# A change to a kernel

A Trainium2 kernel in Tile. Each change is traced through the code before it is run; then its result is given, and at the end why.

## The inputs

From the reference program:

~~~python
D_MODEL = 1024
BATCH = 1
SEQ = 1024
DEPTH = 2
CHUNK = 64
N_META = 16
EPS = 1e-6
GLA_HEADS = 4
GLA_DV = D_MODEL // 2 // GLA_HEADS
GLA_DK = GLA_DV // 2
GLA_LOWRANK = 16
GLA_TAU = 16.0
FOX_DH = 64
FOX_HEADS = D_MODEL // 2 // FOX_DH
Q_BLOCK = 128
FORGET_BIAS_INIT = 4.0
D_FF = 128 * (-(-8 * D_MODEL // (3 * 128)))
CONV_W = 3
GLA_WIDTH = GLA_HEADS * GLA_DV
FOX_WIDTH = FOX_HEADS * FOX_DH
MIX_WIDTH = GLA_WIDTH + FOX_WIDTH
IN_SIZES = (GLA_HEADS * GLA_DK, GLA_HEADS * GLA_DK, GLA_WIDTH, GLA_WIDTH, GLA_LOWRANK,
            FOX_WIDTH, FOX_WIDTH, FOX_WIDTH, FOX_HEADS)
N_IN = sum(IN_SIZES)
kernel_name = "hymba_style_gla_fox_convffn_streaming"
_drawn_inputs = setup_inputs
def setup_inputs(seed: int = 0) -> dict:
    key = jax.random.key(seed)
    ks = jax.random.split(key, 16)
    def nrm(k, shape, scale):
        return jax.random.normal(k, shape, jnp.float32) * scale
    return {
        'x': nrm(ks[0], (BATCH, SEQ, D_MODEL), 1.0),
        'meta_tokens': nrm(ks[1], (N_META, D_MODEL), 1.0),
        'attn_norm': 1.0 + nrm(ks[2], (DEPTH, D_MODEL), 0.02),
        'w_in': nrm(ks[3], (DEPTH, D_MODEL, N_IN), D_MODEL ** -0.5),
        'w_alpha_up': nrm(ks[4], (DEPTH, GLA_LOWRANK, GLA_HEADS * GLA_DK), GLA_LOWRANK ** -0.5),
        'b_alpha': nrm(ks[5], (DEPTH, GLA_HEADS * GLA_DK), 0.1),
        'b_forget': FORGET_BIAS_INIT + nrm(ks[6], (DEPTH, FOX_HEADS), 0.5),
        'gla_norm': 1.0 + nrm(ks[7], (DEPTH, GLA_WIDTH), 0.02),
        'fox_norm': 1.0 + nrm(ks[8], (DEPTH, FOX_WIDTH), 0.02),
        'w_out': nrm(ks[9], (DEPTH, MIX_WIDTH, D_MODEL), MIX_WIDTH ** -0.5),
        'ffn_norm': 1.0 + nrm(ks[10], (DEPTH, D_MODEL), 0.02),
        'w_up': nrm(ks[11], (DEPTH, D_MODEL, 2 * D_FF), D_MODEL ** -0.5),
        'conv_w': nrm(ks[12], (DEPTH, CONV_W, 2 * D_FF), CONV_W ** -0.5),
        'conv_b': nrm(ks[13], (DEPTH, 2 * D_FF), 0.02),
        'w_down': nrm(ks[14], (DEPTH, D_FF, D_MODEL), D_FF ** -0.5),
        'final_norm': 1.0 + nrm(ks[15], (D_MODEL,), 0.02),
    }
def setup_inputs(seed=0):
    import zlib
    import numpy as np
    out = dict(_drawn_inputs(seed))
    spreads = {}
    factors = {'gla_norm': 5.837,
     'fox_norm': 3.224,
     'ffn_norm': 3.241,
     'conv_b': 3.03,
     'final_norm': 2.872}
    for name, (base, spread) in spreads.items():
        noise = np.random.default_rng([zlib.crc32(name.encode()), seed]).standard_normal(out[name].shape)
        drawn = base * np.exp(spread * noise) if base else spread * noise
        out[name] = __import__('jax').numpy.asarray(drawn.astype(out[name].dtype))
    for name, factor in factors.items():
        out[name] = (out[name] * factor).astype(out[name].dtype)
    return out
~~~

## The kernel

This version passes the check below. Parts that the changes do not touch are left out, as marked.

~~~python
from contextlib import ExitStack
import numpy as np
import concourse.bass as bass
import concourse.tile as tile
from concourse import mybir
from concourse._compat import with_exitstack
from concourse.masks import make_identity
F32 = mybir.dt.float32
F32R = mybir.dt.float32r
BF16 = mybir.dt.bfloat16
AF = mybir.ActivationFunctionType
ALU = mybir.AluOpType
# ... lines 13 to 17 left out
DEPTH = 2
META = 16
T = META + SEQ
KD = D // 128
# ... lines 22 to 24 left out
CH = [(0, 400), (400, 384), (784, 256)]
# ... lines 26 to 29 left out
CH_FOX = [(0, 344), (344, 348), (692, 348)]
SCORES = [(0, 460), (460, 464), (924, 116)]
P_BUFS = 5
NSLOT = 33
M_GK, M_GQ, M_GV, M_GR, M_REM, M_FQ, M_FK, M_FV, M_WO, M_UP = 0, 2, 4, 8, 12, 13, 17, 21, 25, 33
N_M = M_UP + 2 * NFF
# ... lines 36 to 44 left out
class Slots:
# ... lines 46 to 55 left out
    def get(self, dtype, name, shape=(128, T), first=()):
        id = next((i for i in self.free if i in first), None) or next(i for i in self.free if i not in self.lent)
# ... lines 58 to 61 left out
    def put(self, *slots):
        for s in slots:
            self.free.append(s.id)
class Slot:
    def __init__(self, t, id):
        self.t, self.id = t, id
# ... lines 68 to 75 left out
class Work:
    def __init__(self):
        self.q, self.left, self.boxes, self.debt = [], 0.0, [], 0.0
    def after(self, box):
        i = self.boxes.index(box) + 1
        return self.boxes[i] if i < len(self.boxes) else None
    def add(self, gen, cost):
        self.q.append(gen)
        self.left += cost
    def run(self, us):
        us += self.debt
        while us > 0 and self.q:
            try:
                c = next(self.q[0])
                us -= c
                self.left -= c
# ... lines 92 to 94 left out
    def drain(self):
        self.run(1e9)
        self.debt = 0.0
def mm_us(n):
    return max(n / 2400.0, 0.107) + 0.0025
class Kern:
    def __init__(self, ctx, tc, hT0, wm, wd, vec, wau, out):
        self.tc, self.nc, self.ctx = tc, tc.nc, ctx
        self.hT0, self.wm, self.wd, self.wau_d, self.out = hT0, wm, wd, wau, out
# ... lines 104 to 117 left out
        self.slots = Slots()
        self.slots.add(ctx.enter_context(tc.tile_pool(name="slots", bufs=1)), NSLOT, "s")
        dp = ctx.enter_context(tc.tile_pool(name="dr", bufs=1, space=DRAM))
        self.hd = [dp.tile([128, T], F32, name=f"hd{k}") for k in range(KD)]
        self.mixd = [dp.tile([128, T], F32, name=f"mixd{k}") for k in range(KD)]
# ... lines 123 to 128 left out
    def v(self, lyr, off, i=0, rows=slice(None)):
        o = lyr * NV + off + i
        return self.vec[rows, o:o + 1]
    def weights(self, src, slots=None, keep=None):
# ... lines 133 to 135 left out
        if slots:
            HI, LO = slots
        for k0 in range(0, nk, 4):
# ... lines 139 to 141 left out
            if slots:
                hi, lo = HI[:, k0:k0 + 4, :], LO[:, k0:k0 + 4, :]
            elif keep:
# ... lines 145 to 151 left out
            for k in range(n):
                parts.append((hi[:, k, :], lo[:, k, :]))
# ... lines 154 to 166 left out
    def stream(self, tiles):
        ahead = None
        for i, (src, f) in enumerate(tiles):
            w = ahead if ahead is not None else self.weights(src)
            ahead = self.weights(tiles[i + 1][0]) if i + 1 < len(tiles) else None
            f(w)
    def mm3(self, ps, w, x, c0, n, first, last, more=False):
        nc = self.nc
        (wh, wl), (xh, xl) = w, x
        nc.tensor.matmul(ps, wh, xh[:, c0:c0 + n], start=first, stop=False, skip_group_check=more)
# ... lines 177 to 182 left out
    def unit(self, pp, box, src, ks, xs, c0, n, evac, before=None):
        if "w" not in box:
            box["w"] = self.weights(src, box["slots"])
        if before:
            before()
        if not box.get("ahead"):
            box["ahead"] = True
            nxt = box["work"].after(box)
            if nxt is not None and "w" not in nxt:
                nxt["w"] = self.weights(nxt["src"], nxt["slots"])
        w = box["w"]
# ... lines 194 to 201 left out
    def add_tile(self, work, pp, src, xs, chunks, evac, ks=range(KD), w=None, before=None, slots=None):
        box = {"src": src, "work": work, "slots": slots}
        if w is not None:
            box["w"] = w
        work.boxes.append(box)
        for j, (c0, n) in enumerate(chunks):
            work.add(self.unit(pp, box, src, ks, xs, c0, n, evac, (before or {}).get(j)), len(ks) * 3 * mm_us(n))
# ... lines 209 to 215 left out
        for (c0, n), ps in zip(chunks, pss):
            evac(ps[:, :n], c0, n)
    def rsqrt(self, out, v, y0, a, pin=False, scale=1.0):
# ... lines 219 to 225 left out
        nc.vector.scalar_tensor_tensor(out=a, in0=y0, scalar=-0.5 * scale, in1=y0, op0=ALU.mult, op1=ALU.mult)
        nc.vector.tensor_tensor(out=a, in0=a, in1=v, op=ALU.mult)
        nc.vector.scalar_tensor_tensor(out=out, in0=a, scalar=1.5, in1=y0, op0=ALU.add, op1=ALU.mult)
    def norm_begin(self, tp, gain):
        s = self.slots
        return {"x": [(s.get(F32R, f"xh{k}"), s.get(F32R, f"xl{k}")) for k in range(KD)],
                "r": s.get(F32, "r"), "gain": gain, "tp": tp, "done": set(), "fed": set()}
    def norm_feed(self, nm, k, h, c0, n, add=None):
        self.norm_split(nm, k, h, c0, n)
        self.norm_square(nm, h, c0, n, add)
    def norm_split(self, nm, k, h, c0, n):
        nc = self.nc
        if nm["gain"] is not None:
            xh, xl = nm["x"][k]
            nc.scalar.mul(xh[:, c0:c0 + n], h, nm["gain"](k))
            nc.vector.scalar_tensor_tensor(out=xl[:, c0:c0 + n], in0=h, scalar=nm["gain"](k),
                                           in1=xh[:, c0:c0 + n].bitcast(F32), op0=ALU.mult, op1=ALU.subtract)
    def norm_square(self, nm, h, c0, n, add=None):
        nc = self.nc
        first = c0 not in nm["fed"]
        nm["fed"].add(c0)
        acc = nm["r"][:, c0:c0 + n]
        if first:
# ... lines 249 to 253 left out
    def norm_scale(self, nm, pp, c0, n, tag="mm"):
        nc = self.nc
        r = nm["r"][:, c0:c0 + n]
        if c0 not in nm["done"]:
# ... lines 258 to 267 left out
            nc.vector.tensor_scalar(out=vv[:, :n], in0=ps[:, :n], scalar1=1.0 / D, scalar2=EPS,
                                    op0=ALU.mult, op1=ALU.add)
            self.rsqrt(r, vv[:, :n], y0[:, :n], a[:, :n], nm.pop("pin", False))
        return r
    def split(self, hi, lo, src, scale=None):
        nc = self.nc
        if scale is None:
            nc.scalar.copy(hi, src)
            nc.vector.tensor_tensor(out=lo, in0=src, in1=hi.bitcast(F32), op=ALU.subtract)
        else:
            nc.scalar.mul(hi, src, scale)
            nc.vector.scalar_tensor_tensor(out=lo, in0=src, scalar=scale, in1=hi.bitcast(F32),
                                           op0=ALU.mult, op1=ALU.subtract)
    def log_sigmoid(self, dst, tmp, x, b, one):
# ... lines 282 to 285 left out
        nc.vector.tensor_scalar(out=dst, in0=x, scalar1=b, scalar2=0.0, op0=ALU.add, op1=ALU.min)
        nc.vector.tensor_tensor(out=dst, in0=dst, in1=tmp, op=ALU.subtract)
    def head(self, tiles, pp, nm, feed):
        s = self.slots
# ... lines 290 to 295 left out
        for j, (c0, n) in enumerate(CH):
            for t, (src, evac) in enumerate(tiles):
                if j == 0:
                    pair = [s.get(F32R, "wl", (128, KD, 128)) for _ in range(2)] if t else None
                    held += pair or []
                    if t == 0:
                        w.append(feed["w"] if feed else self.narrow_weights(src))
                    else:
                        w.append(self.weights(src, pair))
# ... lines 305 to 309 left out
                if feed and t == 2 and j + 1 < len(CH):
# ... lines 311 to 327 left out
                waiting.append((evac, ps, c0, n))
# ... lines 329 to 335 left out
    def gla_products(self, lyr, p, gp, pp, nm, g):
        nc = self.nc
        s = self.slots
# ... lines 339 to 343 left out
        def ev_k(ps, c0, n):
            nc.vector.tensor_tensor(out=gk[:, c0:c0 + n], in0=ps, in1=rs(c0, n), op=ALU.mult)
            if c0 + n == T:
                self.later.append(lambda: self.gla_decay(lyr, p, gp, pp, g))
        def ev_q(ps, c0, n):
            nc.vector.scalar_tensor_tensor(out=gq[:, c0:c0 + n], in0=ps, scalar=0.125, in1=rs(c0, n),
                                           op0=ALU.mult, op1=ALU.mult)
        def ev_v(hh):
            def ev(ps, c0, n):
                vt = gp.tile([128, 400], F32, tag="vt", name="vt", bufs=3)
                nc.vector.tensor_tensor(out=vt[:, :n], in0=ps, in1=rs(c0, n), op=ALU.mult)
                self.later.append(lambda: self.to_natural(pp, vt, c0, n, self.gv_store(g["gv"][hh], gvm, hh)))
            return ev
        W = lambda m: self.wm[lyr, m]
# ... lines 358 to 366 left out
    def to_natural(self, pp, src, c0, n, store):
        nc = self.nc
        t0, t1 = CTILES[[c for c, _ in CH].index(c0)]
# ... lines 370 to 379 left out
    def gla_decay(self, lyr, p, gp, pp, g):
# ... lines 381 to 384 left out
        for c0, n in CH:
# ... lines 386 to 389 left out
        nc.vector.tensor_tensor_scan(out=A[:], data0=self.reset[:], data1=B[:], initial=0.0,
                                     op0=ALU.mult, op1=ALU.add)
# ... lines 392 to 400 left out
        nc.vector.tensor_tensor(out=gk[:, :T], in0=gk[:, :T], in1=B[:], op=ALU.mult)
    def gla_steps(self, lyr, p, gp, pp, g, fill):
# ... lines 403 to 406 left out
        for (c0, n), (t0, t1) in zip([(0, META), (META, 384)] + CH[1:], [(0, 1), (1, 4)] + CTILES[1:]):
# ... lines 408 to 420 left out
            for j, r0, r1, c in chunks:
# ... lines 422 to 424 left out
                us.append(u)
# ... lines 426 to 431 left out
            for u, (j, r0, r1, c) in zip(us, chunks):
                Sn = gp.tile([128, 128], F32, tag="St", name="St", bufs=8)
                if c is None:
                    nc.vector.tensor_copy(Sn[:], u)
                else:
                    nc.vector.scalar_tensor_tensor(out=Sn[:], in0=S[:], scalar=dec[:, c:c + 1],
                                                   in1=u, op0=ALU.mult, op1=ALU.add)
                S = Sn
                Ss.append(Sn)
# ... lines 441 to 447 left out
            for hh in range(2):
# ... lines 449 to 453 left out
                nc.vector.tensor_scalar(out=vv[:rows, :nt], in0=vv[:rows, :nt], scalar1=1.0 / 128,
                                        scalar2=EPS, op0=ALU.mult, op1=ALU.add)
# ... lines 456 to 459 left out
                nc.vector.tensor_tensor(out=on[:rows, :nt, :], in0=ps,
                                        in1=y0.unsqueeze(2).to_broadcast([rows, nt, 128]), op=ALU.mult)
                ons.append(on)
            fill(3.0)
            for hh in range(2):
# ... lines 465 to 467 left out
                og = gp.tile([128, 384], F32, tag="og", name="og", bufs=2)
                nc.scalar.mul(og[:, :n], tr[:].rearrange("p a b -> p (a b)")[:, :n],
                              self.v(lyr, V_GN, 2 * p + hh))
                nc.gpsimd.dma_start(self.ogd[2 * p + hh][:, c0:c0 + n], og[:, :n])
            fill(0.7)
        self.slots.put(gk, gq, *gv)
    def fox_products(self, lyr, p, work, sp, pp, nm, q, w=None):
        nc = self.nc
        s = self.slots
        xs = nm["x"]
        rs = lambda c0, n: nm["r"][:, c0:c0 + n]
        q["qA"] = qA = [s.get(F32R, f"qA{e}") for e in range(2)]
        q["kA"] = kA = [s.get(F32R, f"kA{e}") for e in range(2)]
        q["kL"] = kL = [s.get(F32R, f"kL{e}", first=s.lent) for e in range(2)]
        q["V"] = V = [s.get(F32R, f"V{e}", (128, 8, 2, 64)) for e in range(2)]
        q["Vm"] = Vm = self.vmp.tile([FT, 2, 2, 64], F32R, tag="Vm", name="Vm", bufs=2)
        lo, hi = slice(0, 64), slice(64, 128)
        def ev_q(ps, c0, n):
            cs = slice(c0, c0 + n)
            t = sp.tile([128, 400 if self.vt_bufs == 3 else 348], F32, tag="vt", name="qt", bufs=self.vt_bufs)[:, :n]
            nc.vector.scalar_tensor_tensor(out=t, in0=ps, scalar=-0.125, in1=rs(c0, n),
                                           op0=ALU.mult, op1=ALU.mult)
            for e, (own, oth) in enumerate(((lo, hi), (hi, lo))):
                nc.scalar.copy(qA[e][own, cs], t[own])
                nc.gpsimd.tensor_tensor(out=qA[e][oth, cs], in0=t[own], in1=qA[e][own, cs].bitcast(F32),
                                        op=ALU.subtract)
        def ev_k(ps, c0, n):
            cs = slice(c0, c0 + n)
            t = sp.tile([128, 400 if self.vt_bufs == 3 else 348], F32, tag="vt", name="kt", bufs=self.vt_bufs)[:, :n]
            nc.vector.tensor_tensor(out=t, in0=ps, in1=rs(c0, n), op=ALU.mult)
            nc.scalar.copy(kA[0][:, cs], t)
            nc.gpsimd.tensor_tensor(out=kL[0][:, cs], in0=t, in1=kA[0][:, cs].bitcast(F32), op=ALU.subtract)
            if c0 + n == T:
                for k in (kA, kL):
                    for to, x, own in ((k[1], hi, hi), (k[1], lo, hi), (k[0], hi, lo)):
                        nc.sync.dma_start(to[x, :T].bitcast(F32), k[0][own, :T].bitcast(F32))
        def natural(vt, c0, n):
            t0 = 3 * [c for c, _ in CH_FOX].index(c0)
            tr = pp.tile([128, 4, 128], F32, tag="tr", name="tr")
            for j in range(3):
                o = self.start_of(t0 + j) - c0
                nc.tensor.transpose(tr[:FT, j, :], vt[:, o:o + FT], self.ident[:])
            nt = min(3, NT - 1 - t0)
            for e in range(2):
                d = slice(64 * e, 64 * e + 64)
                self.split(V[e][:FT, t0:t0 + nt, 0, :], V[e][:FT, t0:t0 + nt, 1, :], tr[:FT, :nt, d])
                if nt < 3:
                    self.split(Vm[:, e, 0, :], Vm[:, e, 1, :], tr[:FT, 2, d])
        def ev_v(ps, c0, n):
            vt = sp.tile([128, 400 if self.vt_bufs == 3 else 348], F32, tag="vt", name="vt", bufs=self.vt_bufs)
            nc.vector.tensor_tensor(out=vt[:, :n], in0=ps, in1=rs(c0, n), op=ALU.mult)
            self.later.append(lambda: natural(vt, c0, n))
        for m, ev in ((M_FQ + p, ev_q), (M_FK + p, ev_k), (M_FV + p, ev_v)):
            self.add_tile(work, pp, self.wm[lyr, m], xs, CH_FOX, ev, w=w)
# ... lines 522 to 528 stand in the diff
            nc.sync.dma_start(og[:, :n], self.ogd[h][:, c0:c0 + n])
            e = ap.tile([128, 348], F32, tag="ge", name="ge", bufs=1)
            x = ap.tile([128, 348], F32, tag="vt", name="gx", bufs=self.vt_bufs)[:, :n]
            nc.vector.tensor_tensor(out=x, in0=ps, in1=nm["r"][:, c0:c0 + n], op=ALU.mult)
            e, og = e[:, :n], og[:, :n]
            y = ap.tile([128, 348], F32, tag="gy", name="gy", bufs=1)[:, :n]
            nc.vector.tensor_scalar(out=e, in0=x, scalar1=-87.0, scalar2=None, op0=ALU.max)
            nc.scalar.activation(e, e, AF.Exp, scale=-1.0)
            nc.scalar.activation(y, e, AF.Ln, bias=self.ones[:, 0:1])
            nc.scalar.activation(y, y, AF.Exp, scale=-1.0)
# ... lines 539 to 549 stand in the diff
    @staticmethod
    def start_of(i):
        return FIRST + FT * (i - 1) if i else 0
    def fox_scores(self, e, i, q, cb, den, ap, pp):
        nc = self.nc
        rows = self.rows_of(i)
        kend = self.start_of(i) + rows
        qs = slice(kend - rows, kend)
        m = ap.tile([128, 3], F32, tag="m", name="m", bufs=4)
        Ss = []
        for c0, n in SCORES:
            if c0 >= kend:
                break
            k1 = min(c0 + n, kend)
            n = k1 - c0
            S = pp.tile([128, 512], F32, tag="S", name="S")
            nc.tensor.matmul(S[:rows, :n], q["qA"][e][:, qs], q["kA"][e][:, c0:k1], start=True, stop=False)
            nc.tensor.matmul(S[:rows, :n], q["qA"][e][:, qs], q["kL"][e][:, c0:k1], start=False, stop=True)
            ci = len(Ss)
            nc.vector.tensor_tensor_reduce(out=S[:rows, :n], in0=S[:rows, :n], in1=cb[:rows, c0:k1],
                                           scale=1.0, scalar=(BIG if ci == 0 else m[:rows, ci - 1:ci]),
                                           op0=ALU.add, op1=ALU.min, accum_out=m[:rows, ci:ci + 1])
            Ss.append((S, n))
        nch = len(Ss)
        Ps = []
        d3 = den if nch == 1 else ap.tile([128, 3], F32, tag="d3", name="d3", bufs=4)
        for ci, (S, n) in enumerate(Ss):
            if ci < 2:
                P = ap.tile([128, 4 * FT], F32, tag="P", name="P", bufs=P_BUFS)
            else:
                P = ap.tile([FT, FT], F32, tag="Ps", name="Ps", bufs=2)
            nc.scalar.activation(P[:rows, :n], S[:rows, :n], AF.Exp, scale=-1.0, bias=m[:rows, nch - 1:nch],
                                 accum_out=(den if nch == 1 else d3[:rows, ci:ci + 1]))
            Ps.append(P)
        if nch > 1:
            nc.vector.tensor_reduce(out=den, in_=d3[:rows, :nch], axis=AX.X, op=ALU.add)
        return Ps
    def fox_transposes(self, i, ci, P, PT, qoff, pp):
        nc = self.nc
        rows = self.rows_of(i)
        id_ = self.ident[:rows, :rows]
        tr = pp.tile([128, 4, 128], F32, tag="S" if ci == 2 else "tr", name="tr")
        qs = slice(qoff, qoff + rows)
        if ci == 2:
            nc.tensor.transpose(tr[:FT, 0, :FT], P[:FT, :FT], id_)
            self.split(PT[2][:, 0, :], PT[2][:, 1, :], tr[:FT, 0, :FT])
            return
        nt = min(4 * ci + 4, i + 1) - 4 * ci
# ... lines 598 to 602 left out
        self.split(PT[ci][:w, 0, at, qs], PT[ci][:w, 1, at, qs], tr[:w, at, :rows])
# ... lines 604 to 626 left out
        if last < 4 * part + 4:
            nc.scalar.copy(avs[:, e, :width], av[:, :width])
    def fox_fold(self, tiles, avs, den, ap, pp):
        nc = self.nc
        nt = len(tiles)
        rows = self.rows_of(tiles[0])
        fo = pp.tile([128, 2, 2, 2, 64], F32, tag="S", name="fo")
        for ti in range(nt):
            for e in range(2):
                w = rows
                nc.tensor.transpose(fo[:w, ti, e].rearrange("p a b -> p (a b)"),
                                    avs[:, e, FT * ti:FT * ti + w], self.ident[:])
        f = ap.tile([128, 2, 2, 64], F32, tag="ff", name="ff", bufs=1)
        nc.scalar.copy(f[:rows, :nt], fo[:rows, :nt, :, 0])
        nc.vector.tensor_tensor(out=f[:rows, :nt], in0=fo[:rows, :nt, :, 1], in1=f[:rows, :nt], op=ALU.add)
        on = sq = ap.tile([128, 2, 2, 64], F32, tag="fon", name="fon", bufs=1)
        nc.scalar.activation(sq[:rows, :nt], f[:rows, :nt], AF.Square)
        vv, d2, y0, a = (ap.tile([128, 2, 2], F32, tag=f"f{x}", name=f"f{x}", bufs=2)[:rows, :nt] for x in "vdya")
        nc.vector.scalar_tensor_tensor(out=d2, in0=den[:rows, :nt], scalar=64.0 * EPS,
                                       in1=den[:rows, :nt], op0=ALU.mult, op1=ALU.mult)
        nc.vector.tensor_reduce(out=vv, in_=sq[:rows, :nt], axis=AX.X, op=ALU.add)
        nc.vector.tensor_tensor(out=vv, in0=vv, in1=d2, op=ALU.add)
        fl = (lambda x: x) if nt == 2 else (lambda x: x[:, 0, :])
        self.rsqrt(fl(y0), fl(vv), fl(y0), fl(a), scale=1.0 / 64)
        for ti in range(nt):
            nc.vector.tensor_tensor(out=on[:rows, ti], in0=f[:rows, ti],
                                    in1=y0[:, ti, :].unsqueeze(2).to_broadcast([rows, 2, 64]), op=ALU.mult)
        return on
    def fox_store(self, lyr, p, tiles, on, ap, pp, mix):
        nc = self.nc
        n = FT * (len(tiles) - 1) + self.rows_of(tiles[-1])
        tr = pp.tile([128, 4, 128], F32, tag="S", name="tr")
        trf = tr[:].rearrange("p a b -> p (a b)")
        for ti in range(len(tiles)):
            w = self.rows_of(tiles[ti])
            nc.tensor.transpose(trf[:, FT * ti:FT * ti + w],
                                on[:w, ti].rearrange("p a b -> p (a b)"), self.ident[:w, :w])
        c0 = self.start_of(tiles[0])
        if mix is not None:
            self.split(mix[0][:, c0:c0 + n], mix[1][:, c0:c0 + n], trf[:, :n], self.v(lyr, V_XN, p))
            return
        st = ap.tile([128, 2 * FT], F32, tag="fst", name="fst", bufs=1)
        nc.scalar.mul(st[:, :n], trf[:, :n], self.v(lyr, V_XN, p))
        nc.gpsimd.dma_start(self.mixd[4 + p][:, c0:c0 + n], st[:, :n])
    def fox(self, lyr, ap, pp, qs, plan, mix3):
        nc = self.nc
        groups = ((7, 8), (5, 6), (3, 4), (1, 2), (0,))
# ... lines 674 to 680 stand in the diff
            due.setdefault((slot, kind), []).append(f)
        def run(slot, kind):
            for f in due.pop((slot, kind), ()):
# ... lines 684 to 695 stand in the diff
                p, g, e, ti = steps[n]
                tiles = groups[g]
                i = tiles[ti]
                rows = self.rows_of(i)
                if g == 0 and e == 0 and ti == 1:
                    if p:
                        self.slots.put(*cbs[p - 1])
                    cbs[p] = [self.slots.get(F32, "cb") for _ in range(2)]
                    for x in range(2):
                        nc.sync.dma_start(cbs[p][x][:, :T],
                                          self.cd[2 * p + x:2 * p + x + 1, :].to_broadcast([128, T]))
                        self.fox_mask(cbs[p][x], NT - 1)
                if e == 0 and ti == len(tiles) - 1:
                    state[p, g] = {"den": ap.tile([128, 2, 2], F32, tag="den", name="den", bufs=3)}
                st = state[p, g]
                if ti == len(tiles) - 1:
                    st[e] = {}
                with self.tc.high_priority(8):
                    Ps = self.fox_scores(e, i, qs[p], cbs[p][e], st["den"][:rows, ti, e:e + 1], ap, pp)
                if i:
                    self.fox_mask(cbs[p][e], i - 1)
                self.fox_schedule(lyr, at, n, p, e, ti, i, tiles, Ps, st, qs[p], ap, pp, mix3)
            parts = [c for c in "12" if (n, "av" + c) in due or (n, "T" + c) in due]
            work.run(fill_us / (1 + len(parts)))
            run(n, "store")
            run(n, "fold")
            for c in parts:
                run(n, "av" + c)
                run(n, "T" + c)
                work.run(fill_us / (1 + len(parts)))
        work.drain()
        self.slots.put(*cbs[3])
        self.fox_free(qs[3])
    def fox_mask(self, cb, i):
        rows, q0 = self.rows_of(i), self.start_of(i)
        x = cb[:rows, q0:q0 + rows]
        self.nc.gpsimd.tensor_tensor(out=x, in0=x, in1=self.mask[:rows, :rows], op=ALU.add)
    def fox_schedule(self, lyr, at, n, p, e, ti, i, tiles, Ps, st, q, ap, pp, mix3):
        PT = st[e]
        def T_(ci, P):
            def f():
                if ti == len(tiles) - 1 and ci == 0:
                    for key in range(2):
                        PT[key] = ap.tile([FT, 2, 4, 2 * FT], F32R, tag=f"PT{key}", name=f"PT{key}", bufs=1)
                    if i == NT - 1:
                        PT[2] = ap.tile([FT, 2, FT], F32R, tag="PT2", name="PT2", bufs=1)
                self.fox_transposes(i, ci, P, PT, FT * ti, pp)
# ... lines 743 to 770 left out
    def attention(self, lyr, nm, hsrc, chunks, feed):
        tc, nc, s = self.tc, self.nc, self.slots
        with tc.tile_pool(name=f"aps{lyr}", bufs=2, space=PSUM, reuse_waits="tile") as pp2, \
                tc.tile_pool(name=f"aps1{lyr}", bufs=1, space=PSUM, reuse_waits="tile") as pp1, \
                tc.tile_pool(name=f"vm{lyr}", bufs=2, reuse_waits="tile") as self.vmp:
# ... lines 776 to 778 left out
            qs = [{} for _ in range(4)]
            self.vt_bufs = 3
            with tc.tile_pool(name=f"gla{lyr}", bufs=1, reuse_waits="tile") as gp:
                nm["tp"] = gp
                fd = feed(self.wm[lyr, M_REM])
                self.reset = gp.tile([128, T], BF16, name="reset")
                nc.gpsimd.memset(self.reset[:], 1.0)
                nc.gpsimd.memset(self.reset[:, 0:1], 0.0)
                nc.gpsimd.memset(self.reset[:, META:T].rearrange("p (c t) -> p c t", t=64)[:, :, 0:1], 0.0)
                wau = gp.tile([96, 256], F32, name="wau")
                nc.gpsimd.dma_start(wau[:], self.wau_d[:, lyr, :])
                self.wz = wz = gp.tile([96, 256], F32R, name="wz")
                rz = gp.tile([96, T], F32R, tag="rem", name="rz")
                rem = gp.tile([128, T], F32, tag="B", name="rem")
                lc = gp.tile([128, T], F32, tag="A", name="lc")
                lr = slice(32, 40)
                def ev_rem(ps, c0, n):
                    r = self.norm_scale(nm, pp, c0, n)
                    t = gp.tile([40, 400], F32, tag="rt", name="rt", bufs=2)[:, :n]
                    nc.scalar.copy(t, ps[64:104])
                    nc.vector.tensor_tensor(out=t, in0=ps[0:40], in1=t, op=ALU.add)
                    nc.vector.tensor_tensor(out=t, in0=t, in1=r[0:40], op=ALU.mult)
                    hi, lo, hi2 = (rz[a:a + 32, c0:c0 + n] for a in (0, 32, 64))
                    nc.scalar.copy(hi, t[0:32])
                    nc.vector.tensor_tensor(out=lo, in0=t[0:32], in1=hi.bitcast(F32), op=ALU.subtract)
                    nc.gpsimd.tensor_copy(hi2, hi.bitcast(F32))
                    self.log_sigmoid(rem[lr, c0:c0 + n], lc[lr, c0:c0 + n], t[lr],
                                     self.v(lyr, V_BF, 0, lr), self.ones[lr, 0:1])
                    if c0 + n == T:
                        nc.vector.tensor_tensor_scan(out=lc[lr, :], data0=self.ones[lr, 0:1].to_broadcast([8, T]),
                                                     data1=rem[lr, :], initial=0.0, op0=ALU.mult, op1=ALU.add)
                        nc.gpsimd.dma_start(self.cd[:], lc[lr, :])
                        nc.scalar.copy(wz[:], wau[:])
                        nc.vector.tensor_tensor(out=wz[64:96, :], in0=wau[64:96, :], in1=wz[64:96, :].bitcast(F32),
                                                op=ALU.subtract)
                work = Work()
                add = lambda tiles: [self.add_tile(work, pp, src, nm["x"], CH, ev) for src, ev in tiles]
                g = [{"rem": rz}, {"rem": rz}]
                tiles = [(self.wm[lyr, M_REM], ev_rem)] + self.gla_products(lyr, 0, gp, pp, nm, g[0])
                self.head(tiles[:3], pp, nm, fd)
                if fd:
                    fd["end"]()
                add(tiles[3:])
                work.drain()
                self.flush()
                add(self.gla_products(lyr, 1, gp, pp, nm, g[1]))
                self.gla_steps(lyr, 0, gp, pp, g[0], lambda us: work.run(us * 1.6))
# ... lines 826 to 832 stand in the diff
                self.flush()
            self.att, self.vt_bufs = True, 2
            with tc.tile_pool(name=f"att{lyr}", bufs=2, reuse_waits="tile") as ap, \
                    tc.tile_pool(name=f"lent{lyr}", bufs=1, reuse_waits="tile") as lp:
                s.lent = s.add(lp, 2, f"a{lyr}_")
                box = {}
                KORD = (4, 5, 0, 1, 2, 3, 6)
# ... lines 840 to 861 stand in the diff
                        mix = box["mix"] = [(s.get(F32R, f"mh{k}"), s.get(F32R, f"ml{k}")) for k in range(KD)]
                        hT = box["hT"] = land
                        own = box["own"] = [s.get(F32R, "wl", (128, KD, 128)) for _ in range(2)]
                        boxes = [{"src": self.wm[lyr, M_WO + m], "work": w, "slots": own if m % 2 else None}
                                 for m in range(NSPLIT)]
                        boxes[0]["w"] = box["wo"]["w"]
                        w.boxes += boxes
                        def split(j):
                            c0, n = CH[j]
                            for k in KORD:
                                self.split(mix[k][0][:, c0:c0 + n], mix[k][1][:, c0:c0 + n], land[k][:, c0:c0 + n])
                            for m in range(NSPLIT):
                                nc.gpsimd.dma_start(hT[m][:, c0:c0 + n], hsrc[m][:, c0:c0 + n])
                        split(2)
                        boxes[1]["w"] = self.weights(boxes[1]["src"], own)
                        def ev(m):
                            def f(ps, c0, n):
                                h = hT[m][:, c0:c0 + n]
                                nc.vector.tensor_tensor(out=h, in0=ps, in1=h, op=ALU.add)
                            return f
                        before = {(1, 2): lambda: split(1), (1, 1): lambda: split(0)}
                        for m, j in [(m, j) for j in (2, 1, 0) for m in (0, 1)] + [(m, j) for m in (2, 3) for j in (2, 1, 0)]:
                            c0, n = chunks[j]
                            w.add(self.unit(pp, boxes[m], boxes[m]["src"], KORD, mix, c0, n, ev(m), before.get((m, j))),
                                  len(KORD) * 3 * mm_us(n))
                    return w
                self.fox(lyr, ap, pp, qs, plan, lambda: box["mix"][KD - 1])
                s.put(*box["own"])
                box["hT"].append(s.get(F32, "h7"))
            for m in range(NSPLIT, KD):
                nc.sync.dma_start(box["hT"][m][:, chunks[0][0]:T], hsrc[m][:, chunks[0][0]:T])
                s.drop(s.lent)
                s.lent = []
        self.att = self.mixing = False
        return box["mix"], box["hT"]
    def up_operand(self, lyr, j, p, fw, raws, odd):
        if (j, p) in ((2, 1), (2, 2), (3, 2), (4, 2)):
            src = fw.tile([128, 4, 128], F32, tag="raw2", name="raw2")
            self.nc.sync.dma_start(src[:], self.wm[lyr, M_UP + 2 * j][:, 4 * p - 4:4 * p, :])
            return self.up_split(src, fw, odd)
        return self.block_operand(self.wm[lyr, M_UP + 2 * j], self.wm[lyr, M_UP + 2 * j + 1], 4, j, p, fw, raws, odd, j < N_DMA_SUM)
    def block_operand(self, u, g, nk, j, p, fw, raws, odd, by_dma=False):
        nc = self.nc
        if j not in raws:
            q = raws[j] = {}
            for name, src, k0, own in (("A11", u, 0, True), ("A21", g, 0, False), ("A22", g, nk, False), ("A12", u, nk, True)):
                q[name] = self.wp.tile([128, 4, 128], F32, tag="raw", name="raw", bufs=4) if own else \
# ... lines 909 to 923 left out
        elif p == 7:
            combine("A21", "A11", "A21", ALU.subtract)
        elif p == 3:
            combine("A12", "A12", "S2", ALU.subtract)
        src = q[{1: "A11", 2: "A12", 3: "A12", 4: "A22", 5: "S1", 6: "S2", 7: "A21"}[p]]
        return self.up_split(src, fw, odd, nk)
    def up_split(self, src, fw, odd, nk=4):
# ... lines 931 to 937 left out
    def ffn_up(self, lyr, mix, hT, pp, fw, halves, o0, during_last):
        nc, s = self.nc, self.slots
# ... lines 940 to 951 left out
        def put(x, k, src, lo=None):
# ... lines 953 to 969 left out
        def ensure(i):
            while len(ops) < min(i + AHEAD + 1, len(seq)):
                ops.append(self.up_operand(lyr, *seq[len(ops)], fw, raws, len(ops) % 2))
# ... lines 973 to 977 left out
        def scale(h):
# ... lines 979 to 985 left out
            nc.vector.tensor_scalar(out=two(vv), in0=used(ps), scalar1=1.0 / D, scalar2=EPS, op0=ALU.mult, op1=ALU.add)
            self.rsqrt(r, vv, y0, a)
        def first_operand(k):
            h = hT[k][:, sl[0]]
            nc.vector.scalar_tensor_tensor(out=h, in0=h, scalar=gain(k), in1=acc[:, sl[0]], op0=ALU.mult, op1=ALU.mult)
            put(1 + k // 4, k % 4, h)
        turn = {1: (), 3: (4, 5), 4: (6,), 5: (7, 0), 6: (1,), 7: (2, 3)}
        def wout(i, h):
            m = orders[h][i]
            k0 = KD - 1 if m < NSPLIT else 0
            def f(w):
                if h == 1 and i == KD - 1:
                    ensure(0)
                ps = bank2("wo", (0, 1, 2, 0, 1, 3, 2, 1)[i] if h else i % 4)
# ... lines 1000 to 1016 left out
                else:
                    nc.vector.scalar_tensor_tensor(out=diff(m - 4), in0=x, scalar=gain(m), in1=half(gt, m % 2),
                                                   op0=ALU.mult, op1=ALU.subtract)
# ... lines 1020 to 1029 left out
        def wout_weights(h, i):
# ... lines 1031 to 1033 left out
            w = self.weights(self.wm[lyr, M_WO + m][:, KD - 1 if m < NSPLIT else 0:KD, :], keep=keep.get(m))
# ... lines 1035 to 1049 left out
        def make_t2():
            operand(6)
            for k in range(4):
                x, y = diff(k), lowk[k][:, t0]
                nc.vector.tensor_tensor(out=x, in0=x, in1=acc[:, t1], op=ALU.mult)
# ... lines 1055 to 1067 left out
        def make_t1():
            operand(5)
            for k in range(4):
                x, y = highk[k][:, t1], lowk[k][:, t0]
                nc.vector.scalar_tensor_tensor(out=x, in0=x, scalar=gain(4 + k), in1=acc[:, t1], op0=ALU.mult, op1=ALU.mult)
# ... lines 1073 to 1080 left out
        before = {1: second_half, 2: make_t2, 7: make_t3, 8: make_n4, 11: make_t1, 14: make_b22}
        st = {}
        def conv(hb, idx):
# ... lines 1084 to 1086 left out
            for i in (1, 0):
                a = max(o0, 2 - i)
                o = t[:, a:T]
                nc.vector.scalar_tensor_tensor(out=o, in0=hb[:, a - 2 + i:T - 2 + i], scalar=cw(i), in1=o,
                                               op0=ALU.mult, op1=ALU.add)
            s.put(hb)
            return t
        def evacuate(j, p):
            q = st[j]
            add = lambda out, ps: nc.vector.tensor_tensor(out=two(out), in0=used(ps), in1=two(out), op=ALU.add)
# ... lines 1097 to 1104 left out
            elif p == 6:
                copy(q["u"][:, t1])
            elif p == 7:
                q["g"] = s.get(F32, "hg")
                copy(q["g"][:, t1])
            elif p == 4:
                copy(q["g"][:, t0])
            elif p == 3:
# ... lines 1113 to 1119 left out
                nc.vector.tensor_tensor(out=uo, in0=uo, in1=go, op=ALU.mult)
# ... lines 1121 to 1126 left out
        for i, (j, p) in enumerate(seq):
# ... lines 1128 to 1131 left out
            bank, first = {2: "y", 5: "x", 3: "x"}.get(p, "a"), p in (1, 2, 5)
            if first:
# ... lines 1134 to 1136 left out
            for k in range(4):
                hi_, lo_ = (X[p][e][k // 2].t[:, k % 2, :] for e in range(2))
                for c in range(2):
                    self.mm3(ps[:, c, :n], w[k], (hi_, lo_), c * n, n, first and k == 0, k == 3, not first)
# ... lines 1141 to 1145 left out
    def prepare(self, halves, acts, X):
        nc, s = self.nc, self.slots
# ... lines 1148 to 1170 left out
        def fetch():
            if loads:
                ahead.append(loads.pop(0)[1]())
        def use():
            return ahead.pop(0)
        for kind, g0, ng in GROUPS + (("r",) + LAST,):
# ... lines 1177 to 1190 left out
            for k0 in range(0, nk, 2):
                m = min(2, nk - k0)
                def put(p, src):
# ... lines 1194 to 1197 left out
                    X[g0][p].append(([hi, lo] if m == 2 else [hi], h, l))
# ... lines 1199 to 1229 left out
    def pump(self, n, keep=0):
        s = self.slots
# ... lines 1232 to 1234 left out
    def down_blocks(self, lyr, g0, ng, X, pp, fw, halves, after):
        nc, s = self.nc, self.slots
# ... lines 1237 to 1247 left out
        def ensure(i):
            while len(ops) < min(i + 1, len(seq)):
                j, p = seq[len(ops)]
                ops.append(self.block_operand(wd(2 * j), wd(2 * j + 1), nk, j, p, fw, raws, len(ops) % 2))
        def evacuate(j, p):
            q = st[j]
            add = lambda out, ps: nc.vector.tensor_tensor(out=two(out), in0=ps[:, :pieces, :n], in1=two(out), op=ALU.add)
# ... lines 1255 to 1258 left out
            elif p == 2:
                add(q["u"][:, t0], q["y"])
            elif p == 6:
                copy(q["u"][:, t1])
            elif p == 7:
# ... lines 1264 to 1266 left out
            elif p == 4:
# ... lines 1268 to 1270 left out
            elif p == 3:
# ... lines 1272 to 1275 left out
        def run():
            for i, (j, p) in enumerate(seq):
# ... lines 1278 to 1297 left out
                elif j and p == 5:
                    self.pump(1, 4)
        return ensure, run
    def ffn_down(self, lyr, pp, fw, halves, acts, X, ids):
        nc, s = self.nc, self.slots
# ... lines 1303 to 1307 left out
        def load_residual():
            for k in range(KD):
                hT.append(s.get(F32, f"h{k}", first=ids))
# ... lines 1311 to 1344 left out
        for kind, g0, ng in GROUPS:
            if kind == "s":
                parts.append((g0, ng))
                continue
            if not parts or not isinstance(parts[-1], list):
                parts.append([])
            parts[-1] += [(kind, g0, ng, m) for m in range(KD)]
        def fetch(tiles):
            if len(ahead) < len(tiles):
                _, g0, ng, m = tiles[len(ahead)]
                ahead.append(self.weights(self.wd[lyr, m][:, g0:g0 + ng, :]))
# ... lines 1356 to 1384 left out
    def down_last(self, lyr, hT, pp, dchunks, acts, at_end, es):
        nc, s = self.nc, self.slots
        g0, ng = LAST
        w, held = [], []
        for m in range(KD):
# ... lines 1390 to 1392 left out
            w.append(self.weights(self.wd[lyr, m][:, g0:g0 + ng, :], [x[:, m % 2, :, :] for x in pair]))
        nxt = at_end()
        a = [acts[j] for j in range(g0, g0 + ng)]
        for c0, n in dchunks:
            for m in range(KD):
# ... lines 1398 to 1402 left out
                final = nxt["gain"] is None
                if final and c0 + n == T and m >= KD // 2:
                    sq = nxt["tp"].tile([128, 256], F32, tag="sql", name="sql", bufs=4)[:, :n]
                    nc.scalar.activation(sq, h, AF.Square)
                    nxt.setdefault("late", []).append(sq)
# ... lines 1408 to 1411 left out
                elif m == 3 and c0 != dchunks[0][0]:
# ... lines 1413 to 1425 left out
    def final(self, nm, hT, pp, c0, n, pool=3):
# ... lines 1427 to 1433 left out
        for k in range(KD):
            t = self.slots.get(F32, "ot")
            h = hT[k][:, c0:c0 + n]
            if on_pool[k]:
                nc.gpsimd.tensor_tensor(out=t[:, :n], in0=h, in1=r, op=ALU.mult)
            else:
                nc.vector.scalar_tensor_tensor(out=t[:, :n], in0=h, scalar=gain(k), in1=r, op0=ALU.mult, op1=ALU.mult)
            (nc.scalar if k % 2 else nc.sync).dma_start(self.out[k, :, c0 - META:c0 - META + n], t[:, :n])
            self.slots.put(t)
    def run(self):
        tc, nc, s = self.tc, self.nc, self.slots
        nm = self.norm_begin(None, lambda k: self.v(0, V_AN, k))
        def feed(src):
            land = [s.get(F32, "hin") for _ in range(KD)]
            part = lambda j, k: (land[k][:, CH[j][0]:sum(CH[j])], *CH[j])
            def load(j):
                c0, n = CH[j]
                for k in range(KD):
                    nc.sync.dma_start(land[k][:, c0:c0 + n], self.hT0[k, :, c0:c0 + n])
            w = self.narrow_weights(src)
            return {"w": w, "load": load,
                    "split": lambda j: [self.norm_split(nm, k, *part(j, k)) for k in range(KD)],
                    "square": lambda j: [self.norm_square(nm, *part(j, k), nc.vector if j == 0 or (j == 1 and k % 2) else None) for k in range(KD)],
                    "end": lambda: s.put(*land)}
        hsrc = [self.hT0[k] for k in range(KD)]
        for lyr in range(DEPTH):
            last = lyr == DEPTH - 1
            chunks = CH_LAST if last else CH
            mix, hT = self.attention(lyr, nm, hsrc, chunks, feed)
            o0 = CH_OUT[0][0] if last else 0
            dch = CH_OUT if last else CH
# ... lines 1465 to 1468 left out
            with tc.tile_pool(name=f"ffn{lyr}", bufs=1, reuse_waits="tile") as fp, \
                    tc.manual_schedule(engines={mybir.EngineType.PE}):
                ids = s.add(fp, 6, f"e{lyr}_")
                with tc.tile_pool(name=f"ups{lyr}", bufs=1, space=PSUM, reuse_waits="tile") as pp, \
                        tc.tile_pool(name=f"up{lyr}", bufs=7, reuse_waits="tile") as fw:
# ... lines 1474 to 1476 left out
                with tc.tile_pool(name=f"dps{lyr}", bufs=8, space=PSUM, reuse_waits="tile") as pp, \
                        tc.tile_pool(name=f"down{lyr}", bufs=1, reuse_waits="tile") as dp:
# ... lines 1479 to 1493 left out
def kernel_body(ctx: ExitStack, tc: tile.TileContext, hT0, wm, wd, vec, wau, out):
    Kern(ctx, tc, hT0, wm, wd, vec, wau, out).run()
def layout(x, meta_tokens, attn_norm, w_in, w_alpha_up, b_alpha, b_forget, gla_norm, fox_norm, w_out,
# ... lines 1497 to 1503 left out
    wm = cols.reshape(DEPTH, KD, 128, N_M, 128).transpose(0, 3, 2, 1, 4)
# ... lines 1505 to 1518 left out
    return {"hT0": hT0, "wm": wm, "wd": wd, "vec": vec, "wau": wau}
_OUTS = [((KD, 128, SEQ), 'float32')]
def kernel(**inputs):
# ... lines 1522 to 1526 left out
    for name, a in layout(**{k: np.asarray(v) for k, v in inputs.items()}).items():
        a = np.ascontiguousarray(a)
        arrays[f"in_{name}_dram"] = a
        args.append(nc.dram_tensor(f"in_{name}_dram", a.shape, mybir.dt.from_np(a.dtype), kind="ExternalInput").ap())
    for i, (shape, dtype) in enumerate(_OUTS):
        dt = mybir.dt.from_np(np.dtype(dtype))
        args.append(nc.dram_tensor(f"out_{i}_dram", shape, dt, kind="ExternalOutput").ap())
# ... lines 1534 to 1538 left out
~~~

## The check

Each version is built for the chip and then run in the instruction-level simulator with its race detector on. The run must end, and the outputs must be finite and agree with the reference within bounds. A version can fail by a data race, a semaphore race, a deadlock, NaN or inf, wrong values, a read of memory that it has not written, or a refusal by the build. The simulator fills memory that was never written with NaN and refuses most reads of bytes that still belong to an earlier tile. Tile gives a tile its slot at its first write; tiles of one tag take their slots in the order in which the code first writes them, while other ready work may be reordered; a deadlock over slots is found when the kernel is built.

## Change 1, to the kernel above

~~~diff
--- before.py
+++ after.py
@@ -522,7 +522,7 @@
             w = None
     def fox_free(self, q):
         self.slots.put(*q["qA"], *q["kA"], *q["kL"], *q["V"])
-    def gr_products(self, lyr, h, work, ap, pp, nm, dst=None):
+    def gr_products(self, lyr, h, work, ap, pp, nm, w=None):
         nc = self.nc
         def ev(ps, c0, n):
             og = ap.tile([128, 348], F32, tag="gog", name="gog", bufs=2)
@@ -539,11 +539,9 @@
             nc.vector.tensor_tensor(out=og, in0=x, in1=og, op=ALU.mult)
             nc.vector.scalar_tensor_tensor(out=e, in0=e, scalar=1.0, in1=y, op0=ALU.add, op1=ALU.mult)
             nc.vector.scalar_tensor_tensor(out=y, in0=e, scalar=-2.0, in1=y, op0=ALU.add, op1=ALU.mult)
-            to = og if dst is None else dst[:, c0:c0 + n]
-            nc.vector.scalar_tensor_tensor(out=to, in0=y, scalar=-1.0, in1=og, op0=ALU.mult, op1=ALU.mult)
-            if dst is None:
-                nc.gpsimd.dma_start(self.mixd[h][:, c0:c0 + n], og)
-        self.add_tile(work, pp, self.wm[lyr, M_GR + h], nm["x"], CH_FOX if dst is None else CH_FOX[::-1], ev)
+            nc.vector.scalar_tensor_tensor(out=og, in0=y, scalar=-1.0, in1=og, op0=ALU.mult, op1=ALU.mult)
+            nc.gpsimd.dma_start(self.mixd[h][:, c0:c0 + n], og)
+        self.add_tile(work, pp, self.wm[lyr, M_GR + h], nm["x"], CH_FOX if h < 3 else CH_FOX[::-1], ev, w=w)
     @staticmethod
     def rows_of(i):
         return FT if i else FIRST
@@ -674,7 +672,7 @@
         steps = [(p, g, e, ti) for p in range(4) for g in range(5) for e in range(2)
                  for ti in reversed(range(len(groups[g])))]
         first = [steps.index((p, 0, 0, 1)) for p in range(4)]
-        starts = [f + 4 for f in first] + [first[3] + 8, len(steps) + 8]
+        starts = [f + 4 for f in first] + [first[3] + 6, len(steps) + 8]
         cbs, state, due = {}, {}, {}
         work, p_next = plan(-1), 0
         def at(slot, kind, f):
@@ -684,12 +682,14 @@
                 f()
         for n in range(len(steps) + 8):
             if p_next < 5 and n == starts[p_next]:
-                work.drain()
+                if p_next != 3:
+                    work.drain()
                 if 0 < p_next < 4:
                     self.fox_free(qs[p_next - 1])
-                work = plan(p_next)
+                work = plan(p_next) or work
                 p_next += 1
-            fill_us = work.left / max(starts[p_next] - n, 1)
+            until = starts[4 if p_next == 3 and n >= first[3] else p_next]
+            fill_us = work.left / max(until - n, 1)
             for kind in ('av0', 'T0'):
                 run(n, kind)
             if n < len(steps):
@@ -826,7 +826,7 @@
                 work.drain()
                 self.flush()
                 self.fox_products(lyr, 0, work, gp, pp, nm, qs[0])
-                coming = {"src": self.wm[lyr, M_FQ + 1], "slots": None}
+                coming = {"src": self.wm[lyr, M_GR], "slots": None}
                 work.boxes.append(coming)
                 self.gla_steps(lyr, 1, gp, pp, g[1], lambda us: work.run(us * 1.3))
                 work.drain()
@@ -840,22 +840,24 @@
                 def plan(p):
                     w = Work()
                     if p < 0:
-                        return w
-                    if p < 3:
-                        self.fox_products(lyr, p + 1, w, ap, pp, nm, qs[p + 1], None if p else coming["w"])
-                        self.gr_products(lyr, p, w, ap, pp, nm)
+                        self.gr_products(lyr, 0, w, ap, pp, nm, coming["w"])
+                    elif p < 3:
+                        self.fox_products(lyr, p + 1, w, ap, pp, nm, qs[p + 1])
+                        self.gr_products(lyr, p + 1, w, ap, pp, nm)
+                        if p == 2:
+                            box["wo"] = {"src": self.wm[lyr, M_WO], "slots": None}
+                            w.boxes.append(box["wo"])
                     elif p == 3:
                         self.mixing = True
                         land = box["land"] = [s.get(F32, f"h{k}") for k in range(KD - 1)]
-                        for k in (4, 5, 0, 1, 2):
-                            nc.gpsimd.dma_start(land[k][:, :T], self.mixd[k][:])
-                        self.gr_products(lyr, 3, w, ap, pp, nm, land[3])
-                        box["wo"] = {"src": self.wm[lyr, M_WO], "slots": None}
-                        w.boxes.append(box["wo"])
+                        for k in KORD[:-1]:
+                            c0, n = CH[2]
+                            nc.gpsimd.dma_start(land[k][:, c0:c0 + n], self.mixd[k][:, c0:c0 + n])
+                        return None
                     elif p == 4:
                         land = box["land"]
-                        for c0, n in reversed(CH):
-                            nc.gpsimd.dma_start(land[6][:, c0:c0 + n], self.mixd[6][:, c0:c0 + n])
+                        for k in KORD[:-1]:
+                            nc.gpsimd.dma_start(land[k][:, 0:CH[2][0]], self.mixd[k][:, 0:CH[2][0]])
                         for x in nm["x"]:
                             s.put(*x)
                         s.put(nm["r"])
~~~

### Trace

1. The hunks, in the diff's order.
- `gr_products`: `dst` becomes `w`. The result always goes into `og` and by `gpsimd.dma_start` to `self.mixd[h]`. Chunk order is reversed for h = 3. Tags `gog`, `ge`, `vt`, `gy`.
- `fox`, `starts`: entry 4 moves from `first[3] + 8` to `first[3] + 6`.
- `fox`, loop: no drain at `p_next == 3`, `work = plan(p_next) or work`, and a new `until`.
- `attention`: `coming` now names `M_GR` instead of `M_FQ + 1`.
- `plan`: gr(0) moves to plan(-1), gr(p+1) to plan(p), and `box["wo"]` to plan(2). Plan(3) loads columns 784..1039 of six `land` tiles. Plan(4) loads columns 0..783 of `KORD[:-1]`. The old load of `land[6]` from `self.mixd[6]` is gone.

2. The schedule numbers. Groups hold 2+2+2+2+1 = 9 tiles, times 2 heads = 18 steps per p, 72 in all. `first` = 0, 18, 36, 54. New `starts` = 4, 22, 40, 58, 60, 80, and the loop runs n = 0..79. So `starts[5]` = 80 is never reached as n, and `p_next < 5` guards it too.

3. Does `coming["w"]` exist at plan(-1)? `work.boxes.append(coming)` follows the three tiles of `fox_products(lyr, 0, ...)`. The first unit of the third tile runs `nxt["w"] = self.weights(nxt["src"], nxt["slots"])`, and `work.drain()` before the attention pool makes sure that unit has run. The key is set, and the source `wm[lyr, M_GR]` is head 0, which is what plan(-1) multiplies. In plan(0) `fox_products` gets `w=None`, so `add_tile` leaves "w" out and `unit` loads on demand. That is consistent.

4. Does gr(h) find its `ogd[h]`? `gla_steps` writes `self.ogd[2 * p + hh]` for p = 0 and 1, heads 0 to 3, and both runs precede the attention pool. Head 0 at plan(-1) and head 3 at plan(2) both have a writer. `nm["x"]` and `nm["r"]` are released only in plan(4).

5. Is gr(0) finished when plan(0) replaces the work? For n = 0..3 `until` is `starts[0]` = 4, so the work is spread over four steps, and at n = 4 `p_next` = 0 is not 3, so `work.drain()` runs. Closed by that line.

6. Are q, k and V of p = 3 issued before step 54? Plan(2) starts at n = 40 with three fox tiles and one gr tile of equal cost. For n = 40..53 `until` = 58, so 14/18 = 0.778 of the cost is spent by n = 54, above the 0.75 of the three fox tiles, of which only the last V chunk's `natural` is still in `self.later`. The fractions match the earlier version up to there.

7. Does plan(3) load mixd[3] before gr(3) has written it? For n = 54..57 `until` = `starts[4]` = 60, so a third of 4/18 is left at n = 58: 0.074 of the work. The first gr(3) chunk, reversed, is (692, 348). It ends at 0.833 of the cost, while 0.926 is spent. That chunk covers columns 784..1039, so its DMA to `mixd[3]` stands before the load in program order, and Tile orders the DRAM write and read. Chunks (344, 348) and (0, 344) are read only in plan(4), at n = 60, after a drain.

8. Does the work survive plan(3)? `return None` makes `plan(p_next) or work` keep the old object. Could a `Work` be falsy in the other cases? The printed class defines neither `__len__` nor `__bool__`; lines 92 to 94 are inside `run`. The returned object is therefore true and is taken.

9. Is `box["wo"]["w"]` there at plan(4)? `w.boxes.append(box["wo"])` follows gr(3)'s box, so gr(3)'s first unit loads it. That now happens before `self.mixing = True`; whether `weights` looks at that flag is in left-out lines. The key exists in either case.

10. What does plan(4) write into `land`? `land` has `KD - 1` = 7 slots, h0..h6, taken in plan(3) by `s.get(F32, f"h{k}")`. `KORD = (4, 5, 0, 1, 2, 3, 6)`, so `KORD[:-1]` = 4, 5, 0, 1, 2, 3. Plan(3) writes columns 784..1039 of those six and plan(4) columns 0..783 of the same six. Index 6 is in neither loop. The removed line `nc.gpsimd.dma_start(land[6][:, c0:c0 + n], self.mixd[6][:, c0:c0 + n])` was the load of the seventh.

11. Could another line fill `land[6]`? `fox_store` for p = 2 ends in `self.mixd[4 + p]`, that is DRAM `mixd[6]`, or in `mix[0]` and `mix[1]` when `mix` is given; it has no reference to `land`. `box` is local to `attention`, and `fox` receives only `box["mix"][KD - 1]`, which is mix[7]. The residual loads cover `hT[m]` for m in `range(NSPLIT)`; the split at j = 0 to 2 uses m = 0..3, since the sequence names m 0 to 3. The hunk ends at `s.put(nm["r"])`, and the next printed line is `mix = box["mix"] = ...`, so no line lies between them.

12. Who reads `land[6]`? Still in plan(4), `split(2)` is called at once. Its loop `for k in KORD:` includes 6 and runs `self.split(mix[k][0][...], mix[k][1][...], land[k][:, c0:c0 + n])`, i.e. `nc.scalar.copy(hi, src)` on `land[6][:, 784:1040]`. No write to that fresh slot tile precedes it. `split(1)` and `split(0)` repeat it for columns 400..783 and 0..399. This is met on every schedule, in layer 0.

13. What would the read meet? `Slots.get` is mostly left out. A fresh tile without a first write has no data of its own; a reused slot would hold bytes of an earlier tile. Both are the refused kind of read; if such bytes were let through, the sums of `M_WO` would be wrong instead.

14. The remaining place: plan(4) at n = 60 instead of 62. The last step of p = 2 is n = 53, and the loop's tail of 8 suggests stores as late as slot 61; the slots are in left-out lines. With the `mixd[6]` load gone, that ordering no longer matters for land[6]. Slot counts are unchanged: 16 x slots and r are put before `mix` and `own` are taken, and cbs[2] was put at n = 54.

15. Forecast: steps 3 to 9 close. The certain fault is `land[6]`, taken in plan(3), never loaded and read by `split(2)`. It should show as a read of unwritten or foreign bytes; wrong values or NaN would be its later forms, and a refusal at the build a less likely one.

Verdict before the run: it reads memory that it has not written, or goes out of bounds (chance of passing: 4 in 100).

### Result

The version read memory that it had not written, or went out of bounds.

~~~text
RuntimeError: Attempt to read data for sbuf tensor h6_6081 (id: 904) accessed memory that's potentially conflicting with
  - hin_191 (line 60, id: 33)
  - V0_3725 (line 60, id: 548)
~~~

## Trying a fix

Step 12 found this fault. The message's read of `h6_6081` (id 904) is `split(2)` reading `land[6]`, which never got a first write, so its bytes still belong to the slot's earlier tiles `hin_191` (id 33) and `V0_3725` (id 548). The repair must load each chunk before its split.

~~~diff
--- before.py
+++ after.py
@@ -871,4 +871,5 @@
                         def split(j):
                             c0, n = CH[j]
+                            nc.gpsimd.dma_start(land[6][:, c0:c0 + n], self.mixd[6][:, c0:c0 + n])
                             for k in KORD:
                                 self.split(mix[k][0][:, c0:c0 + n], mix[k][1][:, c0:c0 + n], land[k][:, c0:c0 + n])
~~~

Each `split(j)` now first writes exactly the columns of `land[6]` that it reads. Stores of p = 2 likely run until slot 61, the last covering tile 0, while plan(4) runs at 60. Loading everything there could overtake that store; `split(0)` comes only before the fourth unit, about slot 64. The remaining risk is a wrong estimate of the left-out store slots or a fault of slots hidden so far; both seem small. Chance of passing: 85 in 100.

The patched version passed the check.

The pass confirms the missing load of `land[6]` as the fault; the patched version was not run on a chip. The patch cures it and keeps the change. The sentence before the run that `land[6]` "never got a first write" is too strong. `box["hT"]` is `land`, so the loop over `range(NSPLIT, KD)` writes it, but only after `self.fox` and so after the splits have read it. The store slot 61 and the start of `split(0)` at about slot 64 rest on left-out lines, and the run does not test them. The message names no reading instruction; that it is `split(2)` comes from the code.

## Why change 1 failed

The deciding rule is the checker's: most reads of a tile before its own first write are refused, since its bytes then still belong to earlier tiles or were never written. The missing write is in the code. Before the change, the removed load over `reversed(CH)` wrote the tile ahead of every split. The failing version was not run on a chip, but the code settles harm: old bytes would enter the `M_WO` product as `mix[6]`.

The trace in hindsight. Steps 10 to 12 decided it. The counts hold when redone: 72 steps, `starts` 4, 22, 40, 58, 60, 80, and 0.926 of the work spent at n = 58.

One step is false in part. Step 11 says "The residual loads cover `hT[m]` for m in `range(NSPLIT)`", but a second printed loop, `range(NSPLIT, KD)`, also loads `hT[m]`, and `hT` is `land` with one tile added. It runs after `self.fox`, so the finding stands. For the same reason "never loaded" in step 15 holds only up to the reads in the splits.

Steps 9, 13 and 14 name left-out lines. The message settles step 13: the bytes belonged to earlier tiles, so neither NaN nor wrong values came first. Step 14's doubt about late stores matters again once `mixd[6]` is loaded. The patched version takes columns 0..399 in `split(0)`, later than plan(4), so its pass does not show whether a load of them at n = 60 would come after the last store.

To carry over. When a change removes or regroups loads, list the tiles and columns that are written before each read and compare them with what that read takes. Where a new loop runs over a slice of an index tuple, look first at the indices that the slice drops.
